# A change to a kernel

A Trainium2 kernel in raw Bass. Each change is traced through the code before it is run; then its result is given, and at the end why.

## The inputs

From the reference program:

~~~python
D_MODEL = 1024
BATCH = 1
SEQ = 512
DEPTH = 1
CHUNK = 64
POOL_WIDTH = 1024
POOL_WINDOWS = (2, 4, 8, 16)
POOL_GROUPS = len(POOL_WINDOWS)
POOL_GROUP_WIDTH = POOL_WIDTH // POOL_GROUPS
HGRN_WIDTH = 1024
HGRN_EXPAND = 128
HGRN_HEADS = HGRN_WIDTH // HGRN_EXPAND
HGRN_HEAD_V = HGRN_WIDTH // HGRN_HEADS
MIX_WIDTH = POOL_WIDTH + HGRN_WIDTH
IN_WIDTH = 2 * POOL_WIDTH + 4 * HGRN_WIDTH
EPS = 1e-6
GRID_W = 64
CTX_LEN = 256
D_MIX = D_MODEL
C_CONV = D_MIX // 2
CONV_K = 31
N_HEADS = 8
QK_NOPE = 64
QK_ROPE = 32
V_DIM = 64
Q_LORA = 384
KV_LORA = 256
D_FF = 2816
FFN_K = 3
Q_BLOCK = 128
ROPE_THETA = 10000.0
LN_EPS = 1e-5
ALPHA = (2 * DEPTH) ** 0.25
BETA = (8 * DEPTH) ** -0.25
D_IN = 2 * C_CONV + Q_LORA + KV_LORA + QK_ROPE
SOFTMAX_SCALE = (QK_NOPE + QK_ROPE) ** -0.5
_drawn_inputs = setup_inputs
def setup_inputs(seed=0):
    out = dict(first_inputs(seed))
    for name, value in second_inputs(seed + 1).items():
        if name != "x":
            out[name + "_2"] = value
    return out
def setup_inputs(seed=0):
    import zlib
    import numpy as np
    out = dict(_drawn_inputs(seed))
    spreads = {}
    factors = {'ada_b': 4.357,
     'pool_scale': 5.366,
     'hgrn_norm_w': 4.186,
     'norm_post_w': 3.524,
     'ctx_2': 7.958,
     'b_ada_2': 3.485,
     'conv_dw_b_2': 8.0,
     'conv_ln_g_2': 7.4,
     'conv_ln_b_2': 40.026,
     'q_norm_g_2': 8.0,
     'kv_norm_g_2': 8.0,
     'b_o_2': 5.389,
     'ln1_b_2': 2.683,
     'ffn_dw_b_2': 8.0,
     'b_down_2': 5.698,
     'ln2_b_2': 2.823}
    for name, (base, spread) in spreads.items():
        noise = np.random.default_rng([zlib.crc32(name.encode()), seed]).standard_normal(out[name].shape)
        drawn = base * np.exp(spread * noise) if base else spread * noise
        out[name] = __import__('jax').numpy.asarray(drawn.astype(out[name].dtype))
    for name, factor in factors.items():
        out[name] = (out[name] * factor).astype(out[name].dtype)
    return out
~~~

## The kernel

This version passes the check below. Parts that the changes do not touch are left out, as marked.

~~~python
import numpy as np
from contextlib import ExitStack
import concourse.bass as bass
from concourse import mybir
F32 = mybir.dt.float32
F32R = mybir.dt.float32r
U8 = mybir.dt.uint8
ALU = mybir.AluOpType
ACTF = mybir.ActivationFunctionType
AX = mybir.AxisListType
MUL, ADD, SUB = ALU.mult, ALU.add, ALU.subtract
S = 512
# ... lines 13 to 106 left out
    def then_inc(self, sem, *names, by=1):
        sem.n += by
        for name in names:
            if self.ins is None:
                assert name not in sem.at, name
                sem.at[name] = sem.n
            assert sem.at[name] == sem.n, name
        if self.ins is not None:
            self.ins.then_inc(sem.handle, by)
        return self
class Eng:
    def __init__(self, e):
        self.e, self.seen = e, {}
    def wait_ge(self, sem, name=None):
        if self.e is None:
            return
        if isinstance(sem, tuple):
            if name is not None:
                having = [z for z in sem if name in z.at]
                assert having, name
                for z in having:
                    self.wait_ge(z, name)
            return
        value = sem.n if name is None else sem.at[name]
        if self.seen.get(id(sem), 0) < value:
            self.e.wait_ge(sem.handle, value)
            self.seen[id(sem)] = value
# ... lines 134 to 153 left out
    def copy(self, o, i):
        return self.act(o, i, ACTF.Copy)
# ... lines 156 to 166 left out
    def cp(self, o, i):
        return self.put(lambda e: e.tensor_copy(o, i))
# ... lines 169 to 191 left out
    def of(self, name):
        return self.bufs[self.no.get(name, 0)]
# ... lines 194 to 240 left out
class Sems:
    def __init__(self, nc, ctx):
# ... lines 243 to 252 left out
        self.p_sm = sem("p_sm")
        self.a_w, self.v_w = sem("a_w"), sem("v_w")
        self.a_ev, self.v_ev = sem("a_ev"), sem("v_ev")
        self.a_ax, self.v_ax = sem("a_ax"), sem("v_ax")
# ... lines 257 to 263 left out
def vars_of(sems):
    out = []
    for z in (sems.par, sems.idn, sems.msk, sems.cs, sems.c, sems.x, sems.ctx, sems.crow, sems.out, sems.vec, sems.row, sems.raw, sems.early, sems.p_blk, sems.p_sm,
              sems.a_w, sems.v_w, sems.a_ev, sems.v_ev, sems.a_ax, sems.v_ax, sems.a_h, sems.v_h, sems.v_ada,
# ... lines 268 to 274 left out
def build_in(nc, ctx, A, out, consts, masks):
    def sb(name, shape, dt=F32, c=ctx):
        return c.enter_context(nc.sbuf_tensor(name, shape, dt))
    S_ = Sems(nc, ctx)
    EV, AX = (S_.a_ev, S_.v_ev), (S_.a_ax, S_.v_ax, S_.v_s)
# ... lines 280 to 296 left out
    main, aux = Banks(bank[0:4]), Banks(bank[4:8])
# ... lines 298 to 333 left out
    AT = sb("AT", [128, S], F32, c1)
# ... lines 335 to 345 left out
    U = [Q0[:, :], XR[0], XR[1], XR[2], XR[3], E0[:, :], KDT[:, :], AT[:, :]]
# ... lines 347 to 350 left out
    G1R = [AT[:, :], KDT[:, :]]
# ... lines 352 to 434 left out
    def y_bank(i, h):
        return main.of(("y", i, h)) if ("y", i, h) in main.no else aux.of(("y", i, h))
    def oy_bank(i, h):
        return main.of(("oy", i, h)) if h == 0 else aux.of(("oy", i, h))
    def tr_bank(q):
        return (main.of(q), S_.a_ev) if q in main.no else (aux.of(q), S_.a_ax)
# ... lines 441 to 471 left out
    def sp_prog(e):
# ... lines 473 to 489 left out
        for n in range(len(LAY)):
            fetch(n)
            if n == to_x2:
                sp.wait_ge(S_.v_ax, ("dg", 7))
# ... lines 494 to 506 left out
    def pool_prog(e):
# ... lines 508 to 510 left out
        def clear(h):
            g.wait_ge(*((S_.p_sm, ("kv", h - 1)) if h else (S_.v_h, ("h", 3))))
            g.memset(AT[:, :], 0.0).then_inc(S_.g_s, ("at0", h))
# ... lines 514 to 525 left out
        def hgrn(h, step):
# ... lines 527 to 535 left out
            elif step == 15:
                sc = sct(h % 2)
                g.wait_ge(S_.v_s, ("st", h))
                power(sc[:, 4:8], sc[:, 0:4], 4, ("pow", h))
# ... lines 540 to 546 left out
        for step in range(-8, 0):
# ... lines 548 to 552 left out
        def pool_adds(p, m):
            u, src = UP[0], UP[0]
            was = ("d", p, 0) if m else ("d", p + 1, 1) if p < 3 else None
            g.wait_ge(S_.a_ev, ("u", p, m))
# ... lines 557 to 559 left out
                d, dst = 1 << i, UP[1 + i % 2]
                if i:
                    g.wait_ge(S_.g_s)
                op = g.tt(dst[:, 16:], src[:, 16:], src[:, 16 - d:528 - d], ADD)
                op.then_inc(S_.g_s, ("us", p, m) if i == p else ("us", p, m, i))
                src = dst
        def recur(*blocks):
            for nb in blocks:
                for t in range(4):
                    for h, step in heads_at(nb, t):
                        hgrn(h, step)
        recur(32, 33, 34)
        for p in (3, 2, 1, 0):
            for m in range(2):
                if p == 3 and m == 1:
                    recur(35, 36)
                if p == 2 and m == 0:
                    recur(37)
                pool_adds(p, m)
        g.wait_ge(S_.v_s, "cv4")
        power(CST[:, 4:6], CST[:, 2:4], 2, "cpow")
        for c in range(2):
            cs = slice(2 * c, 2 * c + 2)
            g.wait_ge(S_.v_s, ("vy", c))
            power(RY[:, cs], VY[:, cs], 2, ("ry", c))
            g.wait_ge(S_.v_s, ("ex", c))
            power(RR[:, cs], EX[:, cs], 2, ("rr", c))
        g.wait_ge(S_.v_s, ("x1", 3))
        g.memset(VP[:, :, 0:15], 0.0)
        g.memset(VP[:, :, S + 15:S + 30], 0.0).then_inc(S_.g_s, "vp")
        g.wait_ge(S_.v_ax, "rk")
        power(RS[:, 8:14], RS[:, 0:6], 6, "prk")
        g.wait_ge(S_.v_ax, "rq")
        power(sct(0)[:, 4:8], sct(0)[:, 0:4], 4, "prq")
        g.wait_ge(S_.v_h, ("cq", 2))
        g.wait_ge(S_.v_h, ("kr", 2))
        g.memset(VGs[:, :, :, 1, :], 1.0).then_inc(S_.g_s, "vone")
        g.wait_ge(S_.p_sm, ("s", 7, 0))
        for j in (1, 2):
            g.wait_ge(S_.v_cv, ("cv", j))
            g.tt(DG[:, :], DG[:, :] if j > 1 else CV[:, 0, :], CV[:, j, :], ADD).then_inc(S_.g_cv, ("n1", j))
            g.wait_ge(S_.a_cv, ("sq", j))
            g.tt(VP[:, 0, 0:512], VP[:, 0, 0:512], VP[:, j, 0:512], ADD).then_inc(S_.g_cv, ("n2", j))
            g.wait_ge(S_.g_cv)
        g.wait_ge(S_.v_s, "nv")
        power(CNT[:, 8:12], CNT[:, 4:8], 4, "npw")
        for stage, groups in (("o", ((0, 2), (2, 4))), ("f", ((0, 1), (1, 2), (2, 3), (3, 4)))):
            for lo_, hi in groups:
                g.wait_ge(S_.v_s, (stage, "v", lo_))
                power(LR[:, lo_:hi], LV[:, lo_:hi], hi - lo_, (stage, "pow", lo_))
    def act_prog(e):
        a = Eng(e)
        def split(nb):
            if nb >= len(BLOCKS):
                return
            n, at, size = BLOCKS[nb]
            a.wait_ge(raw_sem(n), n)
            if nb >= NW:
                a.wait_ge(S_.p_blk, nb - NW)
            a.copy(WH[nb % NW][:, 0:size], raw_of(n)[:, at:at + size]).then_inc(S_.a_w, nb)
        def after(nb):
            split(nb + NW)
            a.wait_ge(S_.p_blk, nb)
        def hgrn(h, step):
            Vb, Kb, Bb, Qb, Gb = head_bufs(h)
            if step == -6:
                a.wait_ge(S_.p_sm, ("vt", h))
                a.copy(Vb, aux.of(("vt", h))).then_inc(S_.a_ax, ("vt", h))
            if -3 <= step < 4:
                l = step + 4
                half, blk = 1 << (l - 1), 1 << l
                Kv, Qv, Xv = halves_of(l, Kb, QM[h % 2], EW[l - 1])
                if h:
                    a.wait_ge(S_.p_sm, ("sc", h - 1, PIECE[l]))
                a.wait_ge(*((S_.v_s, ("uk", h, l)) if l > 1 else (S_.a_s, ("k", h))))
                a.copy(Xv[:, :, 0:half], Kv[:, :, 0:half]).then_inc(S_.a_s, ("xk", h, l))
                a.wait_ge(S_.v_s, ("uq", h, l))
                a.copy(Xv[:, :, half:blk], Qv[:, :, half:blk]).then_inc(S_.a_s, ("xq", h, l))
            elif step == 6:
                a.wait_ge(S_.p_sm, ("kt", h))
# ... lines 640 to 650 stand in the diff
                    op = a.act(XR[3][:, js(j)], aux.of(("o", h))[:, js(j)], ACTF.Square, acc=sct(h % 2)[:, 8 + j:9 + j])
                op.then_inc(S_.a_s, ("osq", h))
            elif step == 16:
                a.wait_ge(S_.g_s, ("pow", h))
                a.wait_ge(S_.v_h, ("h", 7))
                for j in range(4):
                    op = a.act(XT[:, h, js(j)], aux.of(("o", h))[:, js(j)], ACTF.Identity, scale=sct(h % 2)[:, 4 + j:5 + j])
                op.then_inc(S_.a_ax, ("o", h))
        def recur(nb):
            for t in range(4):
                for h, step in heads_at(nb, t):
                    hgrn(h, step)
        def gates(h):
            Vb, Kb, Bb, Qb, Gb = head_bufs(h)
            a.act(Kb, main.of(("z", h, 1)), ACTF.Sigmoid).then_inc(S_.a_ev, ("z", h, 1))
            a.wait_ge(S_.v_s, "lb")
            a.wait_ge(S_.a_ev, ("z", h, 1))
            a.act(Bb, Kb, ACTF.Identity, bias=LB[:, h:h + 1], scale=OML[:, h:h + 1])
            a.act(Kb, Kb, ACTF.Identity, bias=OML[:, h:h + 1], scale=LT[:, h:h + 1]).then_inc(S_.a_s, ("k", h))
        def head(h, b):
            Vb, Kb, Bb, Qb, Gb = head_bufs(h)
            z = main.of(("z", h, b))
            a.wait_ge(S_.p_blk, 4 * h + b)
            if h > 1:
                a.wait_ge(S_.p_sm, ("qs", h - 2))
            if b == 0:
                a.copy(Vb, z).then_inc(S_.a_ev, ("z", h, b))
            elif b == 1:
                gates(h)
            elif b == 2:
                a.copy(Qb, z).then_inc(S_.a_ev, ("z", h, b))
            else:
                if h > 1:
                    a.wait_ge(S_.v_ax, ("dg", h - 2))
                a.act(Gb, z, ACTF.Silu).then_inc(S_.a_ev, ("z", h, b))
                if h == 0:
                    a.wait_ge(S_.crow, "cr")
                    a.act(ROW["cc"], ROW["cc"], ACTF.Silu)
                    a.act(ROW["c2"], ROW["c2"], ACTF.Silu).then_inc(S_.a_s, "c2")
        a.dma(CR2[0:1, :], A["rows"][0:1, 0:D]).then_inc(S_.c, "c", by=16)
        a.dma(PC[:, :], A["params"][:, :]).then_inc(S_.par, "par", by=16)
        a.dma(IDN[:, :], consts[:, 0:128]).then_inc(S_.idn, "idn", by=16)
        a.wait_ge(S_.par, "par")
        a.wait_ge(S_.v_s, "lt")
        a.act(LT, LT, ACTF.Exp).then_inc(S_.a_s, "lt")
        for c in range(2):
            a.wait_ge(S_.p_sm, ("c", c))
            op = a.act(ROW["c"][:, 512 * c:512 * c + 512], main.of(("z", 0, 2 + c)), ACTF.Silu)
        op.then_inc(S_.a_s, "c")
        for i in (0, 2):
            a.wait_ge(S_.x[i // 2], "x")
            a.act(NORM2[i // 2], XLT[:, i, :], ACTF.Square, scale=2.0 ** -5, acc=sct(0)[:, i:i + 1]).then_inc(S_.a_s, ("xsq", i))
        for i in range(4):
            a.wait_ge(S_.g_s, "xd")
            a.wait_ge(S_.v_s, ("xsq", 3))
            a.act(XLT[:, i, :], XLT[:, i, :], ACTF.Identity, scale=sct(0)[:, 4 + i:5 + i]).then_inc(S_.a_s, ("xs", i))
        def modulated(k):
            a.wait_ge(S_.p_sm, ("xh", k))
            a.wait_ge(S_.v_s, ("a1", k // 2))
            a.act(U[k], aux.of(("xh", k)), ACTF.Identity, bias=M1[:, k:k + 1], scale=A1[:, k:k + 1]).then_inc(S_.a_ax, ("xh", k))
        def h_high(k):
            a.wait_ge(S_.a_ax, ("xh", k))
            a.copy(HH[:, k, :], U[k]).then_inc(S_.a_h, ("h", k))
        modulated(0)
        modulated(1)
        split(0)
        split(1)
        h_high(0)
        h_high(1)
        split(2)
        modulated(2)
        modulated(3)
        split(3)
        h_high(2)
        h_high(3)
        modulated(4)
        h_high(4)
        modulated(5)
        h_high(5)
        a.dma(MK[:, :], masks[:, :]).then_inc(S_.msk, by=16)
# ... lines 731 to 747 left out
        for step in range(-8, 0):
# ... lines 749 to 757 left out
        def mix(kk, src, name, gate=None):
# ... lines 759 to 761 left out
            a.copy(mix_at(kk)[0], src).then_inc(S_.a_h, ("mix", kk))
        def tail(p, m):
# ... lines 764 to 767 left out
            a.copy(DH[:, m, :], src[:, 16:]).then_inc(S_.a_h, ("d", p, m))
        def pool_gate(p, m, nb):
# ... lines 770 to 774 left out
            a.act(GPS[p % 2][:, m, :], main.of(("gp", p, m)), ACTF.Silu).then_inc(S_.a_ev, ("gp", p, m))
        def pool_u(p, m, nb):
# ... lines 777 to 782 left out
            a.copy(UP[0][:, 16:], main.of(("u", p, m))).then_inc(S_.a_ev, ("u", p, m))
        def pool_mix(p, m, nb):
            kk = 2 * p + m
            mix(kk, GPS[p % 2][:, m, :], (S_.v_ev if p else S_.v_ax, ("pm", p, m)), None if kk >= 2 else (S_.p_blk, 53))
            split(nb + NW)
        for h in range(2):
            mix(8 + h, XT[:, h, :], (S_.v_ax, ("dg", h)))
# ... lines 790 to 810 left out
        for h in range(2, 8):
            mix(8 + h, XT[:, h, :], (S_.v_ax, ("dg", h)), (S_.p_blk, 53))
        def y_squares(i, h):
# ... lines 814 to 816 left out
            a.act(XR[3], y_bank(i, h), ACTF.Square, scale=2.0 ** -5, acc=FY2[:, 4 * h + i:4 * h + i + 1])\
                .then_inc(S_.a_ev if ("y", i, h) in main.no else S_.a_ax, ("y", i, h))
            a.act(Q0[:, :], XLT[:, i, hs], ACTF.Square, scale=2.0 ** -5, acc=FE[:, 4 * h + i:4 * h + i + 1])\
                .then_inc(S_.a_st, ("gy2", i, h))
        def h_tile(stage, k, c, bias, scale):
# ... lines 822 to 832 left out
            a.copy(MH[:, k, cs], tscr(k, c)).then_inc(S_.a_h, (stage, k, c))
# ... lines 834 to 838 left out
        def vectors_out(name, n, rows, dst, done):
            a.wait_ge(S_.p_sm, name)
            a.copy(rows[0:8, 0:128 * n], aux.of(name)[0:8, 0:128 * n]).then_inc(S_.a_ax, name)
# ... lines 842 to 883 left out
        def ctx_tile(k):
            name = "hct", k // 2
            a.wait_ge(S_.p_sm, name)
            a.wait_ge(S_.v_s, "sc")
# ... lines 888 to 891 left out
            a.act(tscr(k, 0), (main if k < 6 else aux).of(name)[:, 256 * (k % 2):256 * (k % 2) + 256], ACTF.Identity,
                  bias=MC[:, k:k + 1], scale=SC1C[:, k:k + 1])\
                .then_inc(S_.a_ev if k < 6 else S_.a_ax, ("hctile", k), *[name] * (k % 2))
        def ctx_high(k):
            a.wait_ge(S_.a_ev if k < 6 else S_.a_ax, ("hctile", k))
            a.wait_ge(S_.p_blk, B_OUT + 13)
            a.copy(HCH[:, k, :], tscr(k, 0)).then_inc(S_.a_h, ("hc", k))
# ... lines 899 to 923 left out
        for k in range(8):
            h_tile("h2", k, 1, M2, SC1)
            if k == 3:
                a.wait_ge(S_.p_sm, "kvc")
                a.wait_ge(S_.v_s, ("x1", 3))
                a.copy(CKV[:, :, 0:NCTX], main.of("kvc")[:, :].rearrange("p (m n) -> p m n", m=2)).then_inc(S_.a_ev, "kvc")
        def glu(j, nb):
            a.wait_ge(S_.p_blk, nb + 1)
            a.wait_ge(S_.g_s, "vp")
            a.act(VP[:, j, 15:15 + S], main.of(("u2", j, 1)), ACTF.Sigmoid).then_inc(S_.a_ev, ("u2", j, 1))
# ... lines 934 to 936 left out
        a.copy(CKV[:, 0, NCTX:NKEY], main.of(("kv", 0))).then_inc(S_.a_ev, ("kv", 0))
        a.wait_ge(S_.a_ev)
# ... lines 939 to 944 left out
        a.copy(CKV[:, 1, NCTX:NKEY], main.of(("kv", 1))).then_inc(S_.a_ev, ("kv", 1))
        a.wait_ge(S_.a_ev)
        a.act(PTA[:, NKEY:2 * NKEY], CKV[:, 1, :], ACTF.Square).then_inc(S_.a_s, ("kvq", 1))
        split(80)
        def latent(m):
            split(77 + m + NW)
            a.wait_ge(S_.p_blk, 77 + m)
            a.copy(CQ[:, m, :], main.of(("cq", m))).then_inc(S_.a_ev, ("cq", m))
            a.wait_ge(S_.a_ev)
# ... lines 954 to 959 left out
        for i, (lo, hi) in enumerate(((0, 512), (512, NKEY))):
            for m in range(2):
                a.wait_ge(S_.v_s, ("ckn", i))
                a.copy(CKH[:, m, lo:hi], CKV[:, m, lo:hi]).then_inc(S_.a_h, ("ck", i, m))
        latent(2)
        a.wait_ge(S_.v_s, ("kr", 1))
        a.copy(KR[96:128, :], KR[64:96, :]).then_inc(S_.a_s, "krr")
        a.wait_ge(S_.a_s)
        for i in range(3):
            a.wait_ge(S_.p_blk, 76)
            a.copy(KH[i][64:128, :], KR[64:128, :]).then_inc(S_.a_h, ("kr", i))
# ... lines 971 to 973 left out
        for m in range(3):
            a.wait_ge(S_.v_s, ("cqn", 0))
            a.copy(CH[:, m, :], CQ[:, m, :]).then_inc(S_.a_h, ("cq", m))
# ... lines 977 to 982 left out
        def key_high(h):
            for part, (lo, hi) in enumerate(((NCTX, NKEY), (0, NCTX))):
# ... lines 985 to 987 left out
                z = main.of(("k", h // 2, part))
                op = a.copy(KH[h % 3][0:64, lo:hi], z[64 * (h % 2):64 * (h % 2) + 64, 0:hi - lo])
            op.then_inc(S_.a_h, ("k", h))
        def query_high(h):
            a.wait_ge(S_.v_ev, ("q", h))
            if h > 2:
                a.wait_ge(S_.p_sm, ("s", h - 3, 5))
            a.copy(QH[h % 3], TMPQ[:, :]).then_inc(S_.a_h, ("q", h))
        def value_tiles(g, q):
# ... lines 997 to 1002 left out
            z = main.of(("v", g, q))
            for i in range(2):
                op = a.copy(VGs[:, 2 * q + i, 2 * g:2 * g + 2, 0:3:2, :],
                            z[:, 256 * i:256 * i + 256].rearrange("p (a s n) -> p a s n", a=2, s=2))
            op.then_inc(S_.a_ev, ("v", g, q))
        def maxima(h, j):
            c = 4 * (h % 2) + j
            a.wait_ge(S_.v_ax, ("mx", h, j))
# ... lines 1011 to 1013 left out
        def power_of(h, t):
# ... lines 1015 to 1018 left out
            a.act(PR[s % 3], main.of(("s", h, t)), ACTF.Exp, scale=SCALE).then_inc(S_.a_ev, ("s", h, t))
        def values_out(h):
# ... lines 1021 to 1026 left out
            a.copy(OTS[i][me[0]:me[1], :], z[me[0]:me[1], :])
            a.copy(SU[i][me[0]:me[1], :], z[other[0]:other[1], :]).then_inc(S_.a_ax, ("ov", h))
# ... lines 1029 to 1037 left out
        def pair_high(p):
            a.wait_ge(S_.v_s, ("pair", p))
            a.copy(MH[:, 4 + p, :], OTS[p % 2]).then_inc(S_.a_h, ("m", 4 + p))
# ... lines 1041 to 1101 left out
        for j in range(4):
# ... lines 1103 to 1106 left out
            a.copy(MH[:, j, :], CV[:, j, :]).then_inc(S_.a_h, ("m", j))
# ... lines 1108 to 1132 left out
        for j in range(22):
            ys = [YG[(2 * j + m) % 4] for m in range(2)]
            for m in range(2):
# ... lines 1136 to 1143 left out
                a.act(ys[m], main.of(("up", j, m)), ACTF.Identity, bias=col("ffn_dw_b_2", 22 * m + j),
                      scale=tap(1, 22 * m + j)).then_inc(S_.a_s, ("up", j, m))
            a.wait_ge(S_.v_ev, ("up", j, 0))
            a.act(ys[0], ys[0], ACTF.Silu).then_inc(S_.a_s, ("gs", j))
            a.wait_ge(S_.v_s, ("gv", j))
            a.copy(AH[:, j, :], ys[0]).then_inc(S_.a_h, ("f", j))
# ... lines 1150 to 1165 left out
    def dve_prog(e):
# ... lines 1167 to 1199 left out
        v.wait_ge(S_.par, "par")
        hlb = col("hgrn_lower_bounds", 0, 8)
        v.tt(LT, hlb, hlb, SUB).then_inc(S_.v_s, "lt")
        for i in (1, 3):
            v.wait_ge(S_.x[i // 2], "x")
            if i > 1:
                v.wait_ge(S_.v_s, ("xsq", 1))
            v.dot(NORM2[2], XLT[:, i, :], XLT[:, i, :], MUL, sct(0)[:, i:i + 1], scale=1.0 / D).then_inc(S_.v_s, ("xsq", i))
        v.wait_ge(S_.a_s, ("xsq", 2))
        v.wait_ge(S_.v_s, ("xsq", 3))
        v.ts(sct(0)[:, 8:12], sct(0)[:, 0:4], EPS1, None, ADD).then_inc(S_.v_s, "xv")
        def first_dots(p, shift):
            for n in FIRST_ADA:
                if LAY[n][2] == 2 * p + 8 * (1 - shift):
                    for i, vec in dots_of(n):
                        dot(n, i, vec)
        def scales(p):
            ks = slice(2 * p, 2 * p + 2)
            v.wait_ge(S_.v_ada, ("ada_w", 2 * p + 9, "c"))
            v.wait_ge(S_.v_ada, ("ada_w", 2 * p + 1, "c"))
            v.stt(A1[:, ks], M1[:, 8 + 2 * p:10 + 2 * p], 1.0, col("norm_pre_w", 2 * p, 2), ADD, MUL)\
                .then_inc(S_.v_s, ("a1", p))
        def h_low_first(*ks):
            for k in ks:
                lo(HL[:, k, :], U[k], HH[:, k, :], ("h", k), ("h", k))
        first_dots(0, 0)
        first_dots(0, 1)
        scales(0)
        first_dots(1, 0)
        split(0)
        split(1)
        first_dots(1, 1)
        scales(1)
        split(2)
        first_dots(2, 0)
        first_dots(2, 1)
        scales(2)
        split(3)
        h_low_first(4)
        first_dots(3, 0)
        h_low_first(5)
        first_dots(3, 1)
        scales(3)
        h_low_first(6, 7, 0, 1, 2, 3)
        def hgrn(h, step):
            Vb, Kb, Bb, Qb, Gb = head_bufs(h)
            Qm = QM[h % 2]
            def up(l):
                half, blk = 1 << (l - 2), 1 << (l - 1)
                Kv, Qv = halves_of(l - 1, Kb, Qm)
                f = pairs_of(h, l - 1)
                n = 512 // blk
                if l == 2:
                    v.wait_ge(S_.p_sm, ("sc", h, 0))
                else:
                    v.wait_ge(S_.g_s, ("tot", h, l - 1))
                    v.wait_ge(S_.v_s, ("uq", h, l - 1))
                v.wait_ge(S_.a_s, ("xk", h, l - 1))
                v.tt(Kv[:, :, 0:half], Kv[:, :, 0:half], f[:, :, 1:2].broadcast_to([128, n, half]), MUL).then_inc(S_.v_s, ("uk", h, l))
                v.wait_ge(S_.a_s, ("xq", h, l - 1))
                v.tt(Qv[:, :, half:blk], Qv[:, :, half:blk], f[:, :, 0:1].broadcast_to([128, n, half]), MUL)\
                    .then_inc(S_.v_s, ("uq", h, l))
            def sc(l):
                half, blk = (0, 128) if l == 0 else (1 << (l - 1), 1 << l)
                o = AT[:, :].rearrange("p (j n b) -> p j n b", n=128 // blk, b=blk)[:, :, :, half:blk]
                at = 256 * (1 - l % 2)
                bk = aux.of(("sc", h, PIECE[l]))
                d = (bk if l == 0 else bk[:, at:at + 256]).rearrange("p (j n b) -> p j n b", j=4, b=blk - half)
                m = MKv[:, l, :].rearrange("p (j n b) -> p j n b", j=1, b=blk)[:, :, :, half:blk]\
                    .broadcast_to([128, 4, 128 // blk, blk - half])
                v.wait_ge(S_.p_sm, ("sc", h, PIECE[l]))
                if l == 0:
                    v.wait_ge(S_.g_s, ("at0", h))
                    v.wait_ge(S_.msk, "m")
                else:
                    v.wait_ge(S_.v_ax, ("in", h, l - 1))
                v.where(o, m, d).then_inc(S_.v_ax, ("in", h, l), *[("sc", h, PIECE[l])] * (l % 2 == 0))
            if step == -3:
                v.wait_ge(S_.a_s, ("k", h))
                v.wait_ge(S_.a_ev, ("z", h, 2))
# ... lines 1280 to 1292 stand in the diff
                    v.wait_ge(S_.p_sm, ("qs", h - 1))
                for c in range(3):
                    kv = aux.of(("kv", h))[:, js(c)]
                    if c == 0:
                        op = v.cp(SS[:, 0, :], kv)
                    else:
                        v.wait_ge(S_.v_s)
                        op = v.stt(SS[:, c, :], SS[:, c - 1, :], totals(h, 8)[:, c:c + 1], kv, MUL, ADD)
                    op.then_inc(S_.v_s, *[("ss", h), ("kv", h)] * (c == 2))
            elif step == 15:
                v.wait_ge(S_.a_s, ("osq", h))
                v.ts(sct(h % 2)[:, 0:4], sct(h % 2)[:, 8:12], 1.0 / 128, EPS1, MUL, ADD).then_inc(S_.v_s, ("st", h))
            elif step == 19:
                v.wait_ge(S_.p_sm, ("dg", h))
                v.wait_ge(S_.a_ev, ("z", h, 3))
                v.stt(XT[:, h, :], aux.of(("dg", h)), col("hgrn_norm_w"), Gb, MUL, MUL)\
                    .then_inc(S_.v_ax, ("dg", h))
        v.wait_ge(S_.a_s, "lt")
        v.recip(OML, LT).then_inc(S_.v_s)
        v.wait_ge(S_.v_s)
        v.tt(LT, LT, OML, MUL).then_inc(S_.v_s)
        v.wait_ge(S_.v_s)
        v.tt(LB, LT, LT, SUB).then_inc(S_.v_s)
        v.wait_ge(S_.v_s)
        v.ts(LT, LB, 1.0, None, SUB)
        v.ts(OML, LB, -1.0, 1.0, MUL, ADD).then_inc(S_.v_s, "lb")
        first = LATER_ADA[0]
        dot(first, 0, "c")
        split(NW)
        dot(first, 1, "c")
        v.wait_ge(S_.msk, "m")
        for n in (1, 2, 3):
            split(NW + n)
        for step in range(-8, 0):
            hgrn(0, step)
        for h in range(1, 8):
            for b in range(4):
                nb = 4 * h + b
                for t in range(4):
                    for h2, step in heads_at(nb, t):
                        hgrn(h2, step)
                    dots(nb, t)
                after(nb)
        def mix_low(kk, src):
            lo(mix_at(kk)[1], src, mix_at(kk)[0], ("mix", kk), ("mix", kk))
        def tail(p, m):
            src, wd = UP[1 + p % 2], 2 << p
            v.wait_ge(S_.g_s, ("us", p, m))
            v.tt(src[:, 16:16 + wd], src[:, 16:16 + wd], FAC[:, 16 * p:16 * p + wd], MUL).then_inc(S_.v_s)
            v.wait_ge(S_.v_s)
            v.stt(src[:, 16:], src[:, 16:], 1.0 / wd, UP[0][:, 16:], MUL, SUB).then_inc(S_.v_s, ("pd", p, m))
            lo(DL[:, m, :], src[:, 16:], DH[:, m, :], ("d", p, m), ("d", p, m))
        def pool_mix(p, m, nb):
            v.wait_ge(S_.p_blk, nb)
            kk = 2 * p + m
            x = GPS[p % 2][:, m, :]
            v.wait_ge(S_.a_ev, ("gp", p, m))
            bks, sem = (main, S_.v_ev) if p else (aux, S_.v_ax)
            v.stt(x, bks.of(("pm", p, m)), col("pool_scale", kk), x, MUL, MUL).then_inc(sem, ("pm", p, m))
            mix_low(kk, x)
            split(nb + NW)
        def with_dots(nb):
            for t in range(4):
                for h, step in heads_at(nb, t) if nb < B_OUT else ():
                    hgrn(h, step)
                dots(nb, t)
        v.wait_ge(S_.v_ada, ("ada_w", 23, "c"))
        v.tt(G1, M1[:, 16:24], col("norm_post_w", 0, 8), MUL).then_inc(S_.v_s, "g1")
        for h in range(2):
            mix_low(8 + h, XT[:, h, :])
        for nb in range(32, 36):
            with_dots(nb)
            if nb == 35:
                tail(3, 0)
            split(nb + NW)
        for p, nb in ((2, 36), (1, 42), (0, 48)):
            with_dots(nb)
            split(nb + NW)
            tail(p + 1, 1)
            with_dots(nb + 1)
# ... lines 1373 to 1400 left out
        for nb in range(B_OUT, B_OUT + 14):
# ... lines 1402 to 1418 left out
            elif nb == B_OUT + 8:
# ... lines 1420 to 1426 left out
                v.ts(SC1C, MC[:, 8:16], 1.0, None, ADD).then_inc(S_.v_s, "sc")
# ... lines 1428 to 1503 left out
        def conv(place):
            for j, k in CONV[place]:
                if k == 0:
                    if j == 3:
                        v.wait_ge(S_.vec, "g2")
                    v.wait_ge(S_.v_ev, ("u2", j, 0))
# ... lines 1510 to 1514 left out
        def glu(j, nb):
            v.wait_ge(S_.a_ev, ("u2", j, 1))
            v.wait_ge(S_.p_blk, nb)
            v.tt(VP[:, j, 15:15 + S], VP[:, j, 15:15 + S], main.of(("u2", j, 0)), MUL).then_inc(S_.v_ev, ("u2", j, 0))
        def roped(part):
            lo_, hi = ((NCTX, NKEY), (0, NCTX))[part]
            n, z = hi - lo_, main.of(("kr", part))
# ... lines 1522 to 1524 left out
            v.tt(KR[64:96, lo_:hi], z[64:96, 0:n], CS[64:96, lo_:hi], MUL).then_inc(S_.v_ev, ("kr", part))
            v.wait_ge(S_.v_ev, ("kr", part))
# ... lines 1527 to 1541 left out
        v.ts(RS[:, 0:6], aux.of("rk")[:, 0:6], 1.0 / 256, EPS2, MUL, ADD).then_inc(S_.v_ax, "rk")
# ... lines 1543 to 1566 left out
        for i in range(3):
            v.wait_ge(S_.a_h, ("kr", i))
            v.tt(KL[i][64:128, :], KR[64:128, :], KH[i][64:128, :].bitcast(F32), SUB).then_inc(S_.v_h, ("kr", i))
            if i == 0:
                v.wait_ge(S_.p_sm, "rq")
                v.ts(sct(0)[:, 0:4], aux.of("rq")[:, 0:4], 1.0 / 384, EPS2, MUL, ADD).then_inc(S_.v_ax, "rq")
# ... lines 1573 to 1596 left out
        def query(h):
# ... lines 1598 to 1600 left out
            v.tt(TMPQ[:, :], main.of(("q", h)), CS[:, NCTX:NKEY], MUL).then_inc(S_.v_ev, ("q", h))
        def query_low(h):
            lo(QL[h % 3], TMPQ[:, :], QH[h % 3], ("q", h), ("q", h))
        def key_low(h):
            v.wait_ge(S_.a_h, ("k", h))
            for part, (lo_, hi) in enumerate(((NCTX, NKEY), (0, NCTX))):
                z = main.of(("k", h // 2, part))[64 * (h % 2):64 * (h % 2) + 64, 0:hi - lo_]
                v.tt(KL[h % 3][0:64, lo_:hi], z, KH[h % 3][0:64, lo_:hi].bitcast(F32), SUB)\
                    .then_inc(S_.v_ev, *[("k", h // 2, part)] * (h % 2), *[("kl", h)] * part)
        def maxima(h, j):
# ... lines 1611 to 1614 left out
            v.maxneg(NM[:, c:c + 1], PB[2 + (j % 2 if h == 0 else 0)][:, 0:NKEY]).then_inc(S_.v_ax, ("mx", h, j), ("mx2", h, j))
# ... lines 1616 to 1665 left out
        v.ts(cv_, st[:, 4:8], 1.0 / 512, EPS2, MUL, ADD).then_inc(S_.v_ax, "cvs")
        v.wait_ge(S_.v_ax, "cvs")
# ... lines 1668 to 1689 left out
        v.ts(CNT[:, 0:1], CNT[:, 0:1], 1.0, None, MUL).then_inc(S_.v_ax, "cvd1", "cvd2")
        def residual(stage, i, h, z, gate, x):
            hs = slice(512 * h, 512 * h + 512)
            done = S_.v_ax if h == (stage == "o") else S_.v_ev
# ... lines 1694 to 1753 left out
        for j in range(22):
            ys = [YG[(2 * j + m) % 4] for m in range(2)]
            for m in range(2):
# ... lines 1757 to 1759 left out
                y, z = ys[m], main.of(("up", j, m))
                v.wait_ge(S_.a_s, ("up", j, m))
                v.stt(y[:, 1:S], z[:, 0:S - 1], tap(0, 22 * m + j), y[:, 1:S], MUL, ADD).then_inc(S_.v_s, ("dw", j, m))
                v.wait_ge(S_.v_s, ("dw", j, m))
                v.stt(y[:, 0:S - 1], z[:, 1:S], tap(2, 22 * m + j), y[:, 0:S - 1], MUL, ADD)\
                    .then_inc(S_.v_ev, ("up", j, m))
            v.wait_ge(S_.a_s, ("gs", j))
            v.wait_ge(S_.v_ev, ("up", j, 1))
            v.tt(ys[0], ys[0], ys[1], MUL).then_inc(S_.v_s, ("gv", j))
            lo(AL[:, j, :], ys[0], AH[:, j, :], ("f", j), ("f", j))
        def f_residual(i, h):
            tile_done("fy", i, h, B_DOWN + 10, B_DOWN + 21)
            residual("f", i, h, (main if h else aux).of(("fy", i, h)), row_of["g2"], YG[0])
        def last_half(c):
            gate, cs, x = row_of["g2"], slice(512 + 256 * c, 768 + 256 * c), YG[c][:, 0:256]
            z = (aux.of("fy3") if c else main.of(("fy", 3, 1)))[:, 0:256]
            v.wait_ge(S_.p_sm, ("fy3", c))
            v.wait_ge(S_.v_st)
            v.tt(x, z, gate[:, cs], MUL).then_inc(S_.v_ev)
            v.wait_ge(S_.v_ev)
# ... lines 1780 to 1833 left out
    def pe_prog(e):
        pe = Eng(e)
        def take(name, at=None):
            bk = main.take(name, at)
            if main.before(name) is not None:
                pe.wait_ge(EV, main.before(name))
# ... lines 1840 to 1891 left out
        def plain_tile(b, k):
            n = FIRST_W[b // 2]
            pe.wait_ge(raw_sem(n), n)
            pe.wait_ge(S_.a_ax, ("xh", k))
            return pe.mm(zs[b], raw_of(n)[:, 1024 * (b % 2) + 128 * k:1024 * (b % 2) + 128 * k + 128], U[k], k == 0, False)
        def first_tile(b, k):
            wh, wl = WH[b], WL[b]
            pe.wait_ge(S_.v_w, b)
            pe.wait_ge(S_.v_h, ("h", k))
            op = pe.mm3(zs[b], wh[:, js(k)], wl[:, js(k)], hh(k), hl(k), False, k == 7)
            if k == 7:
                op.then_inc(S_.p_blk, b)
        pe.wait_ge(S_.c, "c")
        pe.wait_ge(S_.g_s, "ones")
        for c in range(2):
            pe.mm(zs[2 + c], ONES[0:1, :], CR2[0:1, 512 * c:512 * c + 512], True, True).then_inc(S_.p_sm, ("c", c))
        awake(WARM[0])
        x_tiles(0, 1, 2, 3)
        awake(WARM[1])
        for b in range(2):
            for k in (0, 1):
                plain_tile(b, k)
        x_tiles(4, 5)
        for b in (2, 3):
            for k in (0, 1):
                plain_tile(b, k)
        for n in range(2):
            for b in (2 * n, 2 * n + 1):
                for k in (2, 3):
                    op = plain_tile(b, k)
            op.then_inc(S_.p_sm, ("plain", FIRST_W[n]))
            if n == 0:
                x_tiles(6, 7)
        for p, bs in ((2, (0, 1)), (2, (2, 3)), (3, (1, 0)), (3, (2, 3))):
            for k in (2 * p, 2 * p + 1):
                for b in bs:
                    first_tile(b, k)
        def hgrn(h, step):
            Vb, Kb, Bb, Qb, Gb = head_bufs(h)
            def sc(bk, l, at, n):
                half, blk = (0, 64) if l == 0 else (1 << (l - 1), 1 << l)
                k, q = (Kb, Qb) if l == 0 else (EW[l - 1], EW[l - 1])
                for c in range(8):
                    cs, rs = slice(64 * c, 64 * c + 64), slice(64 * (c % 2), 64 * (c % 2) + 64)
                    op = pe.mm(bk[rs, at + n * c:at + n * c + n], k[:, cs],
                               q[:, cs].rearrange("p (n b) -> p n b", b=blk)[:, :, half:blk], True, True)
                return op
            def turned_v(h):
                bk = take_aux(("vt", h), 3)
                pe.wait_ge(S_.a_ev, ("z", h, 0))
                for j in range(4):
                    op = pe.tr(bk[:, js(j)], head_bufs(h)[0][:, js(j)], IDN[:, :])
                op.then_inc(S_.p_sm, ("vt", h))
            if step == -7 and h == 0:
                turned_v(0)
            elif step == -3:
                bk = take_aux(("sc", h, 0), 3)
                pe.wait_ge(S_.a_s, ("k", h))
                pe.wait_ge(S_.a_ev, ("z", h, 2))
                sc(bk, 0, 0, 64).then_inc(S_.p_sm, ("sc", h, 0))
            elif step == 5:
                for l in (1, 3, 5):
                    bk = take_aux(("sc", h, PIECE[l]), PIECE[l])
                    pe.wait_ge(S_.a_s, ("xq", h, l + 1))
                    sc(bk, l, 0, 32)
                    sc(bk, l + 1, 256, 32).then_inc(S_.p_sm, ("sc", h, PIECE[l]))
                bk = take(("s7", h), 3)
                pe.wait_ge(S_.a_s, ("xq", h, 7))
                for j in range(4):
                    op = pe.mm(bk[64 * (j % 2):64 * (j % 2) + 64, 64 * (j // 2):64 * (j // 2) + 64], EW[6][:, 128 * j:128 * j + 64],
                               EW[6][:, 128 * j + 64:128 * j + 128], True, True)
                op.then_inc(S_.p_sm, ("sc", h, 4))
                bk = take_aux(("kt", h), 0)
                pe.wait_ge(S_.v_s, ("uk", h, 8))
                for j in range(4):
                    op = pe.tr(bk[:, js(j)], Kb[:, js(j)], IDN[:, :])
                op.then_inc(S_.p_sm, ("kt", h))
            elif step == 9:
                if h < 7:
                    turned_v(h + 1)
# ... lines 1972 to 1978 stand in the diff
                pe.wait_ge(S_.a_ax, ("kt", h))
                for j in range(3):
                    op = pe.mm(kv[:, js(j)], KDT[:, js(j)], Vb[:, js(j)], True, True)
                op.then_inc(S_.p_sm, ("kv", h))
            elif step == 13:
                bk = aux.of(("o", h))
                pe.wait_ge(S_.v_s, ("ss", h))
                for j in range(1, 4):
                    op = pe.mm(bk[:, js(j)], QM[h % 2][:, js(j)], SS[:, j - 1, :], False, j == 3, True)
                op.then_inc(S_.p_sm, ("qs", h))
            elif step == 18:
                bk = take_aux(("dg", h), 0)
                pe.wait_ge(S_.a_ax, ("o", h))
                for j in range(4):
                    op = pe.tr(bk[:, js(j)], XT[:, h, js(j)], IDN[:, :])
                op.then_inc(S_.p_sm, ("dg", h))
        for h in range(1, 8):
            for b in range(4):
                nb = 4 * h + b
                def tick(t):
                    if nb == 4 and t == 0:
                        for step in range(-8, 0):
                            hgrn(0, step)
                    for h2, step in heads_at(nb, t):
                        hgrn(h2, step)
                tiles(take(("z", h, b), (nb - 4) % 3), nb, hh, hl, TK, 8, tick)
        def pool_mix(p, m, nb):
            tiles(take(("pm", p, m)) if p else take_aux(("pm", p, m)), nb, lambda k: DH[:, k, :], lambda k: DL[:, k, :], (), 2,
                  ready=lambda k: ("d", p, k))
        def pool_tiles(name, nb):
            def tick(t):
                for h, step in heads_at(nb, t):
                    hgrn(h, step)
            tiles(take(name, (nb - 4) % 3 if nb < 38 else None), nb, hh, hl, TK, 8, tick)
        for m in range(2):
            pool_tiles(("gp", 3, m), 32 + m)
        for m in range(2):
            pool_tiles(("u", 3, m), 34 + m)
        for p, nb in ((2, 36), (1, 42), (0, 48)):
            for m in range(2):
                pool_tiles(("gp", p, m), nb + m)
            pool_tiles(("u", p, 0), nb + 2)
            for m in range(2):
                pool_mix(p + 1, m, nb + 3 + m)
            pool_tiles(("u", p, 1), nb + 5)
        def rows(bks, nb, xs, first, last, which=range(4), done=True):
            wh, wl = WH[nb % NW], WL[nb % NW]
            pe.wait_ge(S_.v_w, nb)
            for q, (xh, xl, ready) in enumerate(xs):
                cs = slice(512 * q, 512 * q + 512)
                pe.wait_ge(*ready)
                for i in which:
                    op = pe.mm3(bks[i], xh[:, js(i)], xl[:, js(i)], wh[:, cs], wl[:, cs], first and q == 0, last and q == 1)
            if done:
                op.then_inc(S_.p_blk, nb)
            return op
        def by_token(bks, blocks, name, alone=False, turn=None, early=()):
            for i in range(4):
                for n, (nb, xs) in enumerate(blocks):
                    if turn and i == 3 and n == 3:
                        turn()
                    if n == 0 and i in early:
                        continue
                    op = rows(bks, nb, xs, alone and n == 0, n == 3, (i,), i == (2 if early and n == 0 else 3))
                if i < 3:
                    op.then_inc(S_.p_sm, (name, i))
        def mixes(k):
            return [(*mix_at(kk % 16), (S_.v_h, ("mix", kk % 16))) for kk in (k, k + 1)]
        def turned(name, *cols):
            for n, z in enumerate(cols):
                op = pe.tr(aux.of(name)[0:8, js(n)], z, IDN[:, :])
            op.then_inc(S_.p_sm, name)
        ys = [take(("y", i, 0)) for i in range(3)] + [take_aux(("y", 3, 0))]
        at = aux.no[("y", 3, 0)]
        for n, k in enumerate((4, 6, 8, 2, 10, 12, 14, 0)):
            if n == 4:
                for m in range(2):
                    pool_mix(0, m, B_OUT + 4 + m)
            rows(ys, B_OUT + n + 2 * (n >= 4), mixes(k), n == 0, n == 7)
            if n == 0:
# ... lines 2059 to 2169 left out
        def scores(h, t):
            bk = take(("s", h, t), t % 2)
            pe.wait_ge(S_.v_h, ("q", h))
            pe.wait_ge(S_.v_ev, ("kl", h))
# ... lines 2174 to 2178 left out
        def values(h, t):
            bk = take_aux(("ov", h), 2 + h % 2) if t == 0 else aux.of(("ov", h))
            pe.wait_ge(S_.g_s, "vone")
            pe.wait_ge(S_.a_ev, ("v", h // 4, 2))
            pe.wait_ge(S_.a_ev, ("s", h, t))
# ... lines 2184 to 2241 left out
        halves(B_UP, [("up", 0, 0), ("up", 0, 1), ("up", 1, 0)], "h3",
               lambda: turn_tiles("h3", 1, XLT, "x2", {0: 3, 1: 1, 2: 2, 3: 0}))
        for i in range(3, 44):
            tiles(take(("up", i // 2, i % 2)), B_UP + i, hh, hl, (), 8)
# ... lines 2246 to 2281 left out
    main.again()
# ... lines 2283 to 2369 left out
~~~

## The check

Each version is built for the chip and then run in the instruction-level simulator with its race detector on. The run must end, and the outputs must be finite and agree with the reference within bounds. A version can fail by a data race, a semaphore race, a deadlock, NaN or inf, wrong values, a read of memory that it has not written, or a refusal by the build. The simulator fills memory that was never written with NaN and refuses most reads of bytes that still belong to an earlier tile.

## Change 1, to the kernel above

~~~diff
--- before.py
+++ after.py
@@ -640,11 +640,6 @@
                 if h:
                     a.wait_ge(S_.p_sm, ("kv", h - 1))
                 a.copy(KDT[:, :], aux.of(("kt", h))).then_inc(S_.a_ax, ("kt", h))
-                a.wait_ge(S_.v_ax, ("in", h, 6))
-                for odd in range(2):
-                    op = a.copy(AT[0:64, :].rearrange("p (j n) -> p j n", n=128)[:, odd:4:2, 64:128],
-                                main.of(("s7", h))[64 * odd:64 * odd + 64, 0:128].rearrange("p (j n) -> p j n", n=64))
-                op.then_inc(S_.a_ev, ("s7", h))
             elif step == 14:
                 a.wait_ge(S_.p_sm, ("qs", h))
                 for j in range(4):
@@ -1280,13 +1275,20 @@
                 if h > 1:
                     v.wait_ge(S_.p_sm, ("qs", h - 2))
                 v.tt(Qm, Qb, Bb, MUL).then_inc(S_.v_s, ("uq", h, 1))
-            if -2 <= step < 5:
+            if -2 <= step < 4:
                 up(step + 4)
+            if step == 3:
+                up(8)
             if step == -1:
                 sc(0)
             elif step == 6:
                 for l in range(1, 7):
                     sc(l)
+                v.wait_ge(S_.p_sm, ("sc", h, 4))
+                for odd in range(2):
+                    op = v.cp(AT[0:64, :].rearrange("p (j n) -> p j n", n=128)[:, odd:4:2, 64:128],
+                              main.of(("s7", h))[64 * odd:64 * odd + 64, 0:128].rearrange("p (j n) -> p j n", n=64))
+                op.then_inc(S_.v_ev, ("s7", h))
             elif step == 10:
                 v.wait_ge(S_.p_sm, ("kv", h))
                 if h:
@@ -1972,7 +1974,7 @@
                 bk = take_aux(("o", h), 0)
                 pe.wait_ge(S_.a_ax, ("vt", h))
                 pe.wait_ge(S_.v_ax, ("in", h, 6))
-                pe.wait_ge(S_.a_ev, ("s7", h))
+                pe.wait_ge(S_.v_ev, ("s7", h))
                 for j in range(4):
                     pe.mm(bk[:, js(j)], AT[:, js(j)], Vb[:, js(j)], j == 0, False, True)
                 kv = take_aux(("kv", h), 1)
~~~

### Trace

1. The diff, in order.
   - ACT `hgrn` step 6: drops `a.wait_ge(S_.v_ax, ("in", h, 6))`, the two copies of main bank `("s7", h)` into `AT[0:64]`, and the `a_ev` increment.
   - DVE ladder: `up` covers steps -2..3, and `up(8)` moves from step 4 to step 3, after `up(7)`. It touches Kb, QM, v_s.
   - DVE step 6: after `sc(1..6)`, waits p_sm `("sc", h, 4)`, issues two `v.cp` into AT, and increments v_ev `("s7", h)`.
   - PE: the wait before the AT matmuls moves from a_ev to v_ev.

2. Removed ACT block. Its waits were `("in", h, 6)` on v_ax and, before it, `("kt", h)` on p_sm. The kt wait stays with the KDT copy. PE issues `("sc", h, 4)` before `("kt", h)` on the same p_sm, so the old copy knew that s7 was complete through kt. The new copy names `("sc", h, 4)` directly, which covers the PSUM read. The other wait, on v_ax, has no line in the new place; step 7 takes it up.

3. Could `up(8)` at step 3 wait on something issued later? It waits for g_s `("tot", h, 7)`, v_s `("uq", h, 7)`, a_s `("xk", h, 7)` and `("xq", h, 7)`.
   - ACT runs `-3 <= step < 4`, so l=7 is at step 3. It needs `("uk", h, 7)` and `("uq", h, 7)`, both issued by `up(7)` just before `up(8)`. The chain is up(7), ACT xk/xq 7, up(8): no cycle.
   - Head h step 3 falls at nb=4h+4, t=3 (head 0 starts at nb=4), beside step 19 of head h-1. ACT's wait on `("dg", h-1)` is in `head(h+1, 3)`, at nb=4h+8, so delaying dg cannot close a loop there.
   - Pool's `("tot", h, 7)` lines are left out; nothing printed makes Pool need a later DVE result.

4. Data of `up(8)`: half=64, blk=128, and it scales the level-7 halves of Kb and QM in place. RAW on `up(7)`: `("uq", h, 7)` is the later v_s increment, so waiting for it also covers uk 7. WAR against ACT's copies to EW[6]: the xk and xq waits precede each write. PE's kt transpose still waits for `("uk", h, 8)`. The ladder is sound, and each v_s name is still incremented once.

5. Bank and semaphore of s7. `take(("s7", h), 3)` waits through `EV = (S_.a_ev, S_.v_ev)` on the previous tenant. For h=0 that is `("z", 0, 3)` in a_ev; for h=1..7 it is `("s7", h-1)`, now in v_ev. The tuple form selects the semaphore that has the name, so both resolve, as does the wait of a later tenant after h=7. For h=3, PE takes the bank at step 5 of head 3, long after DVE's step 6 of head 2. The only printed direct a_ev wait was changed in the diff.

6. Legality of `v.cp`. The source is fp32 PSUM, partitions 0:64 then 64:128, columns 0:128 seen as two blocks of 64. The target is fp32 SBUF partitions 0:64, blocks odd, odd+2, columns 64:128. Shapes are [64, 2, 64] on both sides. DVE already moves PSUM rows at 64 to SBUF rows at 0 in `key_low`. There is a single tensor input, so the two-SBUF-input quadrant rule is not involved. `v.cp` is already used for SS. Legal.

7. Do the copies overlap the preceding DVE write? `sc(6)`: half=32, blk=64, so `o` is all 128 partitions, columns 32:64 and 96:128 of each 128-column block. The copies write rows 0:64, columns 64:128. The intersection is `AT[0:64, 128j+96:128j+128]`: for j=0 columns 96..127, for j=3 columns 480..511. The mask should leave those rows unselected, but the output pattern of the `where` names them.

8. Which line orders `where` of level 6 before the first copy? Between them stands only `v.wait_ge(S_.p_sm, ("sc", h, 4))`. That is a PE count, and PE raises it without looking at `("in", h, 6)`. The last v_ax wait DVE made is `("in", h, 5)`, inside `sc(6)`, so levels 1..5 are closed and level 6 is open. This repeats for h=0, h=3 and h=7.

9. Is queue order enough? The Trainium skill's VectorE page says the DRAIN between DVE ops is a start gap and not a data-visibility fence, and that the following op can see the writer's last columns stale without a semaphore. It measures read-after-write and gives no guarantee for write-after-write. The kernel's own waits treat overlapping DVE writes as needing one. In the i=3 dot, `if i > 1: v.wait_ge(S_.v_s, ("xsq", 1))` guards only the shared scratch `NORM2[2]`; the input slice and accumulator column differ. Inside `sc`, `v.wait_ge(S_.v_ax, ("in", h, l - 1))` guards each next overlapping `where`. By contrast `gates` overwrites Kb in place after reading it, with no wait between the two. So the new pair is a write over a write with completion unordered.

10. Could `v.cp` wait by itself? It is `self.put(lambda e: e.tensor_copy(o, i))`; the body of `put` is left out, and callers such as the SS loop place explicit waits around their ops. No printed line supplies one.

11. The two copies against each other: odd=0 writes blocks 0 and 2, odd=1 writes 1 and 3. Disjoint, and one increment on the second suffices for an in-order engine. PE's AT reads wait for both `("in", h, 6)` and v_ev `("s7", h)`; Pool's next memset waits for `("kv", h-1)`, after those reads. Consumers are covered.

12. Weighing. Ladder, bank handover, names and operands close. Open is the pair `where` of level 6 and the first s7 copy, both writing `AT[0:64, 96:128]` with the `("in", h, 6)` wait lost in the move. It is met first at head 0, step 6, on every schedule. Values would probably come out right, since the mask excludes those rows, so the race detector would be what reports it. The remaining doubt is whether it counts two writes on one engine. The forecast is a data race.

Verdict before the run: it fails with a data race (chance of passing: 21 in 100).

### Result

The version failed with a data race.

~~~text
RaceCondition: Single-core race (core 0)
WRITE(AT) without proper synchronization with prior op WRITE(AT) which is DVE instruction #94, but this WRITE is only synchronized with DVE instructions through #93.
Prior Instruction I-8377 : DVE CopyPredicated wait:S[v_ax]>=6 out=[dt.float32@AT_set+32:[[512, 128], [64, 8], [1, 32]]] in=[dt.uint8@MK_set+800:[[896, 128], [0, 4], [64, 2], [1, 32]], dt.float32@PB3_set+768:[[1024, 128], [1, 256]]]  update:S[v_ax]++1
Current Instruction I-8379 : DVE TensorCopy wait:S[p_sm]>=18 out=[dt.float32@AT_set+64:[[512, 64], [256, 2], [1, 64]]] in=[dt.float32@PB1_set+512:[[1024, 64], [1, 128]]] 
~~~

## Trying a fix

Step 8 found this fault, and step 12 forecast it. Instruction #94 is the level-6 `where`, with output offset 32 and block 64; I-8379 is the odd=0 copy at offset 64. Its only wait is `p_sm` >= 18, so DVE is known through #93. A wait for `("in", h, 6)` on `v_ax` must precede the copies.

~~~diff
--- before.py
+++ after.py
@@ -1286,4 +1286,5 @@
                     sc(l)
                 v.wait_ge(S_.p_sm, ("sc", h, 4))
+                v.wait_ge(S_.v_ax, ("in", h, 6))
                 for odd in range(2):
                     op = v.cp(AT[0:64, :].rearrange("p (j n) -> p j n", n=128)[:, odd:4:2, 64:128],
~~~

The wait counts the increment of the level-6 `where`, which DVE has already issued, so the overlapping writes to AT are ordered and no cycle can arise. Both copies follow it, and they are disjoint from each other. The remaining risk is a second fault hidden by the first: a left-out consumer that still names `("s7", h)` in `a_ev`, or the order of `v_ev` increments against left-out waits. The printed lines show neither, so passing is likely. Chance of passing: 86 in 100.

The patched version passed the check.

The run confirms the added `("in", h, 6)` wait in the simulator; the patched version was not run on a chip. It cures the fault by a real ordering, and both copies stay on DVE. The bound #93 in the message comes from the `v_ax` wait inside `sc(6)`; the `p_sm` wait adds nothing to it.

## Why change 1 failed

The message gives the deciding rule: two overlapping writes on one engine (matmuls on PE apart) need a wait that covers the first one's completion, or an explicit drain. Before the change, ACT's `a.wait_ge(S_.v_ax, ("in", h, 6))` stood between the `where` and the copies, and the order of the engines' queues played no part.

Chip harm is unclear. The Trainium skill's VectorE page says DRAIN is no visibility fence, but measures only read-after-write. The mask probably leaves the shared elements unselected; its contents are not printed.

The trace in hindsight. The forecast was right, and by the real cause. Steps 7 and 8 decided it, and both hold. The message also settles the doubt of step 12, whether two writes on one engine count, and that of step 10, whether `put` adds a wait. Step 3 rested on `heads_at`, step 5 on the bank bookkeeping and step 12 on the mask contents, all left out. The patched version bears out the ladder, the bank handover and the operands in the simulator only.

To carry over. When a block moves onto the engine whose completion it used to wait for (matmuls on PE apart), keep that wait, unless another wait or an explicit drain covers it, if the block reads or writes elements that an earlier instruction's output pattern names, even where a mask should spare them.
